# A change to a kernel

A Trainium2 kernel in Tile for eight cores. Each change is traced through the code before it is run; then its result is given, and at the end why.

## The inputs

From the reference program:

~~~python
D_MODEL = 1024
BATCH = 1
SEQ = 1024
DEPTH = 2
N_AB_LAYERS = (DEPTH + 1) // 2
N_C_LAYERS = DEPTH // 2
RG_WIDTH = D_MODEL
RG_BLOCKS = 8
RG_BLOCK_DIM = RG_WIDTH // RG_BLOCKS
RG_CONV = 4
RG_C = 8.0
HG_WIDTH = D_MODEL
HG_HEAD_DIM = 128
HG_HEADS = HG_WIDTH // HG_HEAD_DIM
HG_CHUNK = 64
AB_IN_WIDTH = 2 * RG_WIDTH + 4 * HG_WIDTH
AB_MIX_WIDTH = RG_WIDTH + HG_WIDTH
AB_SPLITS = [RG_WIDTH, 2 * RG_WIDTH, 2 * RG_WIDTH + HG_WIDTH,
             2 * RG_WIDTH + 2 * HG_WIDTH, 2 * RG_WIDTH + 3 * HG_WIDTH]
RW_WIDTH = 2 * D_MODEL
RW_HEAD_DIM = 64
RW_HEADS = RW_WIDTH // RW_HEAD_DIM
RW_LORA = 64
RMS_EPS = 1e-6
GN_EPS = 64e-5
kernel_name = "hybrid_rglru_hgrn2_rwkv7_trunk"
_first_inputs = setup_float32
_narrow_inputs = setup_float32
~~~

The reference program's inputs, by name, type and shape, before any split over the cores:

~~~text
x: bfloat16 [1, 1024, 1024]
ab_norm_g: bfloat16 [1, 1024]
ab_w_in: bfloat16 [1, 1024, 6144]
rg_conv_w: bfloat16 [1, 4, 1024]
rg_conv_b: bfloat16 [1, 1024]
rg_w_a: bfloat16 [1, 8, 128, 128]
rg_b_a: bfloat16 [1, 1024]
rg_w_x: bfloat16 [1, 8, 128, 128]
rg_b_x: bfloat16 [1, 1024]
rg_lambda: bfloat16 [1, 1024]
hg_lb_logits: bfloat16 [2, 1024]
hg_norm_g: bfloat16 [1, 128]
ab_w_out: bfloat16 [1, 2048, 1024]
c_norm_g: bfloat16 [1, 1024]
c_mu: bfloat16 [1, 6, 1024]
c_w_r: bfloat16 [1, 1024, 2048]
c_w_k: bfloat16 [1, 1024, 2048]
c_w_v: bfloat16 [1, 1024, 2048]
c_w_g: bfloat16 [1, 1024, 2048]
c_w0: bfloat16 [1, 2048]
c_w1: bfloat16 [1, 1024, 64]
c_w2: bfloat16 [1, 64, 2048]
c_a0: bfloat16 [1, 2048]
c_a1: bfloat16 [1, 1024, 64]
c_a2: bfloat16 [1, 64, 2048]
c_k_k: bfloat16 [1, 2048]
c_k_a: bfloat16 [1, 2048]
c_r_k: bfloat16 [1, 32, 64]
c_lnx_g: bfloat16 [1, 2048]
c_lnx_b: bfloat16 [1, 2048]
c_w_o: bfloat16 [1, 2048, 1024]
final_g: bfloat16 [1024]
~~~

## The kernel

This version passes the check below. Parts that the changes do not touch are left out, as marked.

~~~python
import math
from contextlib import ExitStack
from concourse import bass, mybir
from concourse import masks as cmasks
from concourse.libnrt import (
    TRN2_NUM_CORES_PER_NODE,
    PhysicalAddress,
    get_dma_mask_from_physical,
    logical_to_physical_core_id,
)
BF = mybir.dt.bfloat16
F32 = mybir.dt.float32
AF = mybir.ActivationFunctionType
OP = mybir.AluOpType
G8 = [list(range(8))]
AX = ("core_a", "core_b", "hbm")
W = 130
NEG = -math.exp(-0.5)
SLOTS = [1, 2, 4, 3, 5, 6, 7]
def input_shard_spec():
    return {
        "rg_conv_w": (None, None, AX),
# ... lines 23 to 43 left out
PA = [
# ... lines 45 to 52 left out
PB = [
# ... lines 54 to 68 left out
            phys = [logical_to_physical_core_id(first + r, arm.node_id_4, trn_type="TRN2") for r in range(8)]
            masks = [get_dma_mask_from_physical(ph, phys[0]) for ph in phys]
            pa = PhysicalAddress.from_phys(phys[0], node_id=arm.node_id_4)
            if rank == 0:
                cc.wait_entry_barrier(synchronizes=[dst[:]])
                for r in SLOTS:
                    cc.wait_inc(cc.sems[r - 1], bin(masks[r]).count("1"), acquire=[dst[:, r]])
            else:
                cc.remote_dma(
                    dst[:, rank, :],
                    src[:],
                    remote_sem=cc.sems[rank - 1],
                    pid=pa.pnc,
                    routing_id=pa.rid,
                    dma_engine_mask=masks[rank],
                )
def flat_rows(ap, n):
    nd = len(ap.shape)
    f = ap[tuple(slice(None) for _ in range(nd))].flatten()
    return f.rearrange("(r f) -> r f", r=n)
def kernel(tc, ins, outs):
    nc = tc.nc
    V, S, P, T = nc.vector, nc.scalar, nc.gpsimd, nc.tensor
    pid = nc.partition_id()
    E = mybir.EngineType
    CORE3 = {E.Activation, E.DVE, E.PE, E.Pool}
    def mm(out, lhsT, rhs, start=True, stop=True):
        T.matmul(out, lhsT, rhs, start=start, stop=stop, skip_group_check=True)
    def act(out, in_, func, bias=None, scale=1.0, accum_out=None):
        kw = {}
        if bias is not None:
            kw["bias"] = bias
        if accum_out is not None:
            kw["accum_out"] = accum_out
        S.activation(out, in_, func, scale=scale, **kw)
    def ln_exp():
        S.preload_act_table_set("natural_log_exp_and_others")
    def exp_tanh():
        S.preload_act_table_set("exp_and_others")
    def warm(ps, src, n):
        for _ in range(n):
            mm(ps, ident[:], src)
    def flat(x):
        return x.rearrange("p a b -> p (a b)")
    def blk(x):
        return x.rearrange("p (c t) -> p c t", c=8)
    def blk4(x):
        return x.rearrange("p (c t) -> p c t", c=4)
    def a2a(out, in_, pattern, after=None):
        with tc.collective(replica_groups=G8, shared_outs=[out], sems=1) as cc:
            (recv,) = cc.sems
            inc = cc.remote_dma_broadcast_einops(out, in_, remote_sem=recv, **pattern)
            if after is not None:
                after()
            cc.wait_inc(recv, inc, acquire=[out])
    AG = dict(repeat="R p a f -> S p a R f")
    H = [slice(0, 512), slice(512, 1024)]
    HB = [slice(0, 4), slice(4, 8)]
    st_all = ExitStack()
    with st_all:
        cp = st_all.enter_context(tc.sbuf_pool(name="const", bufs=1))
        rp = st_all.enter_context(tc.sbuf_pool(name="rlong", bufs=1, side="right"))
        wg_ = st_all.enter_context(tc.sbuf_pool(name="wg", bufs=1))
        hstk, wstk, ostk = ExitStack(), ExitStack(), ExitStack()
        hp = hstk.enter_context(tc.sbuf_pool(name="hp", bufs=1, side="right"))
        wp = wstk.enter_context(tc.sbuf_pool(name="wts", bufs=1))
        wop = ostk.enter_context(tc.sbuf_pool(name="wop", bufs=1))
        ident = cp.tile([128, 128], BF, name="ident")
        prowA = cp.tile([128, 128], BF, name="prowA")
        prowB = cp.tile([128, 128], BF, name="prowB")
        eps = cp.tile([128, 6], F32, name="eps")
        wrk = [wp.tile([128, 8, 256], BF, name=f"wrk{i}") for i in range(3)]
        wrk.append(wg_.tile([128, 8, 256], BF, name="wrk3"))
        lora1 = wp.tile([128, 8, 128], BF, name="lora1")
        lora2 = wp.tile([128, 256], BF, name="lora2")
        wab = wp.tile([128, 2, 128], BF, name="wab")
        wout = wop.tile([128, 16, 1024], BF, name="wout")
        xown = hp.tile([128, 1024], BF, name="xown")
        xh = hp.tile([8, 1024], BF, name="xh")
        esel = hp.tile([8, W], BF, name="esel")
        ish = hp.tile([128, W], BF, name="ish")
        yg = hp.tile([128, 2, 8, W], BF, name="yg")
        DM = hp.tile([128, 32, 128], BF, name="DM")
        DI = {2: 0, 1: 8, 4: 16, 0: 24}
        hT = rp.tile([128, 8, W], BF, name="hT")
        lT = rp.tile([128, 8, 128], BF, name="lT")
        xig = rp.tile([128, 8, 128], BF, name="xig")
        GG = [rp.tile([128, 8], F32, name=f"GG{p}") for p in range(2)]
        hc = rp.tile([128, 16], F32, name="hc")
        m2 = cp.tile([128, 256], BF, name="m2")
        mL = cp.tile([128, 128], BF, name="mL")
        ones = cp.tile([128, 128], BF, name="ones")
        obd = cp.tile([128, 128], BF, name="obd")
        obdh = cp.tile([128, 128], BF, name="obdh")
        cbd = cp.tile([128, 128], BF, name="cbd")
        bdm = cp.tile([128, 2, 128], BF, name="bdm")
        idp = cp.tile([128, 64], BF, name="idp")
        esrc = cp.tile([8, 9], BF, name="esrc")
        PC = {}
        npar = [0, 0]
        for s_, lst in enumerate((PA, PB)):
            for name, n in lst:
                PC[name] = (s_, npar[s_])
                npar[s_] += n
        pcols = [cp.tile([128, npar[s_]], F32, name=f"pcol{s_}") for s_ in range(2)]
        def col(name, i=0, n=1):
            s_, o = PC[name]
            return pcols[s_][:, o + i : o + i + n]
        def diag(out, cols, n):
            P.affine_select(
                out=out,
                in_=cols.unsqueeze(2).broadcast_to([128, n, 128]),
                compare_op=OP.is_equal,
                fill=0.0,
                base=0,
                pattern=[[0, n], [-1, 128]],
                channel_multiplier=1,
            )
        lwstk, hpstk = ExitStack(), ExitStack()
        hph = hpstk.enter_context(tc.psum_pool(name="hph", bufs=1))
        with lwstk:
            lw = lwstk.enter_context(tc.sbuf_pool(name="l1w", bufs=1))
            win = [lw.tile([128, 8, 128], BF, name=f"win{j}") for j in range(6)]
            xnT = lw.tile([128, 8, 8, 128], BF, name="xnT")
            def ldw(j):
                nc.sync.dma_start(
                    out=win[j][:],
                    in_=ins["ab_w_in"][0, :, bass.ds(pid * 128 + j * 1024, 128)].rearrange("(k p) f -> p k f", p=128),
                )
            with (
                tc.sbuf_pool(name="xp", bufs=1) as xp,
                tc.psum_pool(name="xpt", bufs=2) as xps,
                tc.manual_schedule(engines={E.Activation, E.DVE, E.PE, E.Pool, E.SP}),
            ):
                gbc = xp.tile([128, 1024], BF, name="gbc")
                xn = xp.tile([128, 1024], BF, name="xn")
                xo = xp.tile([128, 8, 128], BF, name="xo")
                nc.sync.dma_start(out=xown[:], in_=ins["x"][0, bass.ds(pid * 128, 128), :])
                nc.sync.dma_start(out=gbc[:], in_=ins["ab_norm_g"][0:1, :].broadcast_to([128, 1024]))
                cmasks.make_identity(nc, ident[:])
                P.memset(esrc[:], 0.0)
                P.tensor_copy(esrc[:, 1:9], ident[0:8, 0:8])
                P.memset(esel[:], 0.0)
                P.memset(prowA[:], 0.0)
                for i, v in enumerate((1e-6, 64e-5, 1.0, 1e-18, -math.log(2.0), 0.0)):
                    P.memset(eps[:, i : i + 1], v)
                ln_exp()
# ... lines 216 to 230 left out
                ss = xp.tile([128, 1], F32, name="ss")
                rs = xp.tile([128, 1], F32, name="rs")
                junk = xp.tile([128, 1024], BF, name="junk")
# ... lines 234 to 236 left out
                tps = [xps.tile([128, 4, 128], BF, name="xps") for _ in range(2)]
# ... lines 238 to 243 left out
                wps = xps.tile([128, 512], F32, name="wps")
# ... lines 245 to 247 left out
                def later():
                    P.memset(win[1][0:1, 0, 0:1], 0.0)
# ... lines 250 to 255 left out
                for k in range(4):
# ... lines 257 to 259 left out
                    )
                nc.sync.dma_start(out=lora1[:, :, 0:64], in_=ins["c_w1"][0].rearrange("(k p) f -> p k f", p=128))
                nc.sync.dma_start(out=lora1[:, :, 64:128], in_=ins["c_a1"][0].rearrange("(k p) f -> p k f", p=128))
                nc.sync.dma_start(out=lora2[0:64, :], in_=ins["c_w2"][0])
                nc.sync.dma_start(out=lora2[64:128, :], in_=ins["c_a2"][0])
# ... lines 265 to 277 left out
            hps = [hph.tile([128, 3, W], F32, name=f"hps{i}") for i in range(3)]
            def hview(d):
                return hps[d // 3][:, d % 3, :]
            def hmix(c):
                for d in range(8):
                    for R_ in range(8):
                        mm(hview(d), wout[:, c * 8 + R_, d * 128 : d * 128 + 128], yg[:, c, R_, :], start=False, stop=(R_ == 7 and c == 1))
# ... lines 285 to 288 left out
            ):
                def pt(shape=None, dt=F32):
                    return pp.tile(shape or [128, 512], dt, name="pp")
# ... lines 292 to 294 left out
                dg = lp.tile([128, 4, 128], BF, name="dg")
                diag(dg[:], col("rg_conv_w", 0, 4), 4)
                sc = lp.tile([128, 16], F32, name="sc")
# ... lines 298 to 300 left out
                act(sc[:, 1:2], sc[:, 1:2], AF.Ln, bias=eps[:, 2:3])
                V.tensor_scalar(sc[:, 2:3], lam, -1.0, 0.0, OP.mult, OP.max)
                V.tensor_tensor(sc[:, 6:7], col("hg_lb_logits", 0), col("hg_lb_logits", 1), OP.subtract)
                exp_tanh()
# ... lines 305 to 314 left out
                def proj(j, n):
                    ps = pt()
                    for k in range(8):
                        mm(ps[:], win[j][:, k, :], flat(xnT[:, k])[:, H[n]], start=(k == 0), stop=(k == 7))
                    return ps
# ... lines 320 to 323 left out
                thf = lp.tile([128, 1024], F32, name="thf")
# ... lines 325 to 327 left out
                lf = lp.tile([128, 1024], F32, name="lf")
                ln_exp()
                act(lf[:], thf[:], AF.Ln, scale=sc[:, 8:9], bias=sc[:, 10:11])
                xa = lp.tile([128, 1028], BF, name="xa")
                P.memset(xa[:, 0:4], 0.0)
                ys = lp.tile([128, 2, 8, W], BF, name="ys")
                P.memset(ys[:, :, :, 0:2], 0.0)
                st = lp.tile([128, 8, 128], BF, name="st")
                P.memset(st[:, 0, :], 0.0)
                kf = lp.tile([128, 1024], F32, name="kf")
                cum = lp.tile([128, 1024], F32, name="cum")
# ... lines 339 to 351 left out
                sga = lp.tile([128, 1024], BF, name="sga")
                sgb = lp.tile([128, 1024], BF, name="sgb")
                def silu(dst, n, ps):
                    sg = lp.tile([128, 512], F32, name="sg", tag="sgrr", bufs=2)
                    act(sg[:], ps[:], AF.Tanh, scale=0.5)
                    V.scalar_tensor_tensor(dst[:, H[n]], sg[:], 1.0, ps[:], OP.add, OP.mult)
                xc = lp.tile([128, 1024], BF, name="xc")
# ... lines 359 to 363 left out
                cumn = lp.tile([128, 8, 128], F32, name="cumn")
                cb = blk(cum[:])
                V.tensor_tensor(cumn[:], cb, cb[:, :, 63:64].broadcast_to([128, 8, 128]), OP.subtract)
                gg = lp.tile([128, 8], F32, name="gg")
# ... lines 368 to 370 left out
                thr = lp.tile([128, 1024], F32, name="thr")
                thi = lp.tile([128, 1024], BF, name="thi")
# ... lines 373 to 379 left out
                ep = lp.tile([128, 8, 128], F32, name="ep")
                en = lp.tile([128, 8, 128], F32, name="en")
                tl = lp.tile([128, 1024], F32, name="tl")
                a = lp.tile([128, 1024], F32, name="a", tag="cum")
                asq = lp.tile([128, 1024], F32, name="asq", tag="lf")
                gx = lp.tile([128, 1024], F32, name="gx", tag="thf")
# ... lines 386 to 390 left out
                ki = lp.tile([128, 8, 128], BF, name="ki")
                ke = lp.tile([128, 7, 128], BF, name="ke")
# ... lines 393 to 395 left out
                qd = lp.tile([128, 8, 128], BF, name="qd")
# ... lines 397 to 404 left out
                vn = lp.tile([128, 8, 128], BF, name="vn")
# ... lines 406 to 412 left out
                ken = lp.tile([128, 7, 128], BF, name="ken")
# ... lines 414 to 418 left out
                sT = lp.tile([128, 8, 128], BF, name="sT")
# ... lines 420 to 426 left out
                hsf = lp.tile([128, 1024], F32, name="hsf", tag="lf")
# ... lines 428 to 455 left out
                for c4 in range(2):
                    o2 = lp.tile([128, 512], BF, name="o2", bufs=2)
# ... lines 458 to 460 left out
                    rr = lp.tile([128, 512], F32, name="rr", bufs=2)
# ... lines 462 to 465 left out
                for c4 in range(2):
                    t_ = lp.tile([128, 512], F32, name="t", tag="sgrr", bufs=2)
# ... lines 468 to 481 left out
        lo = hq.tile([128, 128], BF, name="lo")
        xi = {i: hq.tile([128, 8, 128], BF, name=f"xi{i}") for i in (3, 0, 2, 1, 4)}
        xi[5] = xig
        vstk, tstk = ExitStack(), ExitStack()
        XV = {}
        with tc.psum_pool(name="ph", bufs=1) as ph, tc.manual_schedule(engines=CORE3):
# ... lines 488 to 495 left out
            sps = ph.tile([128, 256], F32, name="sps")
            h2 = hq.tile([128, 8, W], BF, name="h2")
# ... lines 498 to 503 left out
            wps2 = ph.tile([128, 4, 128], F32, name="lerp", bufs=3)
            warm(flat(wps2[:]), wout[:, 0, 0:512], 10)
            rsb = hq.tile([128, W], F32, name="rsb")
# ... lines 507 to 509 left out
            u = hq.tile([128, 8, W], BF, name="u")
            dl = hq.tile([128, 8, 128], BF, name="dl")
# ... lines 512 to 515 left out
            def lerp(i, ns=(0, 1)):
                for n in ns:
                    ps = ph.tile([128, 4, 128], F32, name="lerp", bufs=3)
                    for d4 in range(4):
                        d = 4 * n + d4
                        mm(ps[:, d4, :], ident[:], u[:, d, 2:130], start=(d4 == 0), stop=False)
                        mm(ps[:, d4, :], DM[:, DI[i] + d, :], dl[:, d, :], start=False, stop=True)
                    (S.copy if n == 0 else V.tensor_copy)(xi[i][:, HB[n]], ps[:])
            def lerpv(i):
                for d in range(8):
                    V.scalar_tensor_tensor(xi[i][:, d, :], dl[:, d, :], col("c_mu", i * 8 + d), u[:, d, 2:130], OP.mult, OP.add)
# ... lines 527 to 531 left out
            XV[2] = vpb.tile([128, 8, 8, 128], BF, name="xv2")
            XV[0] = vp.tile([128, 8, 8, 128], BF, name="xv0")
            XV[3] = vp.tile([128, 8, 8, 128], BF, name="xv3")
            with tc.collective(replica_groups=G8, shared_outs=[XV[2][:], lT[:], XV[0][:], XV[3][:]], sems=5) as cc:
                incs = {}
                def send(i, out, in_, pattern):
                    incs[i] = cc.remote_dma_broadcast_einops(out, in_, remote_sem=cc.sems[i], **pattern)
                def recv(i, out):
                    cc.wait_inc(cc.sems[i], incs[i], acquire=[out])
# ... lines 541 to 545 left out
                for d in range(8):
                    mm(sps[:, 0:128], lora1[:, d, :], xi[1][:, d, :], start=(d == 0), stop=(d == 7))
                act(lo[0:64, :], sps[0:64, 0:128], AF.Tanh)
                for d in range(8):
                    mm(sps[:, 128:256], lora1[:, d, :], xi[4][:, d, :], start=(d == 0), stop=(d == 7))
                S.copy(lo[64:128, :], sps[64:128, 128:256])
                recv(0, XV[2][:, HB[0]])
# ... lines 553 to 569 left out
        XV[5] = vgp.tile([128, 8, 8, 128], BF, name="xv5")
        el = st_all.enter_context(tc.sbuf_pool(name="el", bufs=1, side="right", reuse_waits="tile"))
        gate = el.tile([128, 2, 1024], BF, name="gate")
        rk = el.tile([128, 2, 1024], BF, name="rk")
        AR = [el.tile([128, 8, 2, 128], BF, name=f"AR{p}") for p in range(2)]
        NB = [el.tile([128, 8, 128], BF, name=f"NB{p}") for p in range(2)]
        KI = [el.tile([128, 8, 128], BF, name=f"KI{p}") for p in range(2)]
        bonv = rk
        VP = el.tile([128, 8, 2, 3, 64], BF, name="VP")
# ... lines 579 to 582 left out
        def proj2(ps, wi, p, xv, n):
            for k in range(8):
                mm(ps[:], wrk[wi][:, k, p * 128 : p * 128 + 128], flat(xv[:, k])[:, H[n]], start=(k == 0), stop=(k == 7))
        def pt2():
            return pp.tile([128, 512], F32, name="pp2")
        def both(name, shape):
            return {(n, p): (tpb if n == 0 else tp).tile(shape, BF, name=f"{name}{n}{p}") for n in range(2) for p in range(2)}
# ... lines 590 to 595 left out
        def kmm(n, p, ks):
            if ks[0] == 0:
                kps[(n, p)] = pt2()
            ps = kps[(n, p)]
            for k in ks:
                mm(ps[:], wrk[0][:, k, p * 128 : p * 128 + 128], flat(XV[2][:, k])[:, H[n]], start=(k == 0), stop=(k == 7))
        def kcopy(n, p):
            S.copy(kr[n, p][:], kps[(n, p)][:])
        def kev(n, p):
            V.tensor_scalar(kk0[n, p][:], kr[n, p][:], col("c_k_k", p), None, OP.mult)
            ksq = tp.tile([128, 512], BF, name="ksq", bufs=2)
            V.tensor_tensor(ksq[:], kk0[n, p][:], kk0[n, p][:], OP.mult)
            return ksq
        def rinv(n, p, ps):
            rl = tp.tile([128, 512], F32, name="rl", bufs=1)
            act(rl[:], ps, AF.Ln)
            act(ri[n, p][:], rl[:], AF.Exp, scale=-0.5)
# ... lines 613 to 615 left out
        def lora_w():
            for p in range(2):
                t_ = tp.tile([128, 1025], F32, name="th", bufs=2)
                V.memset(t_[:, 0:1], 0.0)
                for n in range(2):
                    ps = pt2()
                    mm(ps[:], lora2[0:64, p * 128 : p * 128 + 128], lTf[0:64, H[n]])
                    act(t_[:, 1 + 512 * n : 513 + 512 * n], ps[:], AF.Tanh, bias=hc[:, p : p + 1], scale=0.5)
                th.append(t_)
        def lora_a():
            for n in range(2):
                for p in range(2):
                    ps = pt2()
                    mm(ps[:], lora2[64:128, p * 128 : p * 128 + 128], lTf[64:128, H[n]])
                    act(tha[n, p][:], ps[:], AF.Tanh, bias=hc[:, 2 + p : 3 + p], scale=0.5)
        def wpart(n, p):
# ... lines 632 to 636 left out
            def fa():
                V.tensor_tensor_scan(
                    cum[:, o_ + 1 : o_ + 513],
                    ones[:, 0:1].broadcast_to([128, 512]),
                    cum[:, o_ + 1 : o_ + 513],
                    0.0 if n == 0 else cum[:, 512:513],
                    OP.add,
                    OP.add,
                )
            def fb():
                cb = blk4(cum[:, o_ : o_ + 512])
                mid = cb[:, :, 64:65]
                cn = tp.tile([128, 4, 129], F32, name="cn", bufs=2)
                V.tensor_tensor(cn[:, :, 0:128], cb, mid.broadcast_to([128, 4, 128]), OP.subtract)
                V.tensor_tensor(cn[:, :, 128:129], blk4(cum[:, o_ + 1 : o_ + 513])[:, :, 127:128], mid, OP.subtract)
                ca = blk(cum[:, 0:1024])
                V.tensor_tensor(GG[p][:, g_].unsqueeze(2), ca[:, g1, 64:65], ca[:, g_, 64:65], OP.subtract)
                d_["cn"] = cn
            def fc():
                cn = d_["cn"]
                act(Wp[n, p][:], cn[:], AF.Exp, scale=0.5 * NEG)
                act(Wn[n, p][:], cn[:, :, 1:129], AF.Exp, scale=-0.5 * NEG)
                act(GG[p][:, g_], GG[p][:, g_], AF.Exp, scale=0.5 * NEG)
            return [fa, fb, fc]
        def kpart(n, p):
            hn = H[n]
            d_ = {}
            def f1():
                kk = tp.tile([128, 512], BF, name="kk", bufs=1)
                V.scalar_tensor_tensor(kk[:], ri[n, p][:], 1e12, kk0[n, p][:], OP.min, OP.mult)
                d_["kk"] = kk
            def f2():
                kk = d_["kk"]
                nb = tp.tile([128, 512], BF, name="nb", bufs=1)
                V.tensor_scalar(nb[:], tha[n, p][:], -0.5, -0.5, OP.mult, OP.add)
                V.tensor_tensor(nb[:], nb[:], kk[:], OP.mult)
                V.tensor_tensor(NB[p][:, HB[n]], blk4(nb[:]), Wn[n, p][:], OP.mult)
                V.tensor_tensor(AR[p][:, HB[n], 0, :], blk4(kk[:]), Wp[n, p][:, :, 0:128], OP.mult)
            def f3():
                kaf = tp.tile([128, 512], BF, name="kaf", bufs=2)
                V.tensor_scalar(kaf[:], tha[n, p][:], hc[:, 4 + p : 5 + p], hc[:, 6 + p : 7 + p], OP.mult, OP.add)
                V.tensor_tensor(kaf[:], kr[n, p][:], kaf[:], OP.mult)
                V.tensor_tensor(KI[p][:, HB[n]], blk4(kaf[:]), Wn[n, p][:], OP.mult)
                d_["kaf"] = kaf
            def f4():
                V.tensor_tensor(rk[:, p, hn], rk[:, p, hn], d_["kaf"][:], OP.mult)
            return [f1, f2, f3, f4]
        def vpart(ps, c):
            for j in range(2):
                for k in range(8):
                    mm(ps[:, j, :], XV[3][:, k, c + j, :], wrk[2][:, k, :], start=(j == 0 and k == 0), stop=(k == 7))
            for j in range(2):
                S.copy(VP[:, c + j, :, 0:3:2, :], ps[:, j, :].rearrange("p (a h v) -> p a h v", a=2, h=2))
        def run(fs_):
            for f in fs_:
                f()
# ... lines 693 to 712 left out
        for p in range(2):
            kcopy(1, p)
        kq = [kpart(0, p) for p in range(2)]
        run(kq[0][0:2] + kq[1][0:2])
        rps = [pt2() for _ in range(2)]
        for p in range(2):
            proj2(rps[p], 1, p, XV[0], 0)
        for p in range(2):
            V.tensor_tensor(AR[p][:, HB[0], 1, :], blk4(rps[p][:]), Wp[0, p][:, :, 1:129], OP.mult)
            act(rk[:, p, H[0]], rps[p][:], AF.Copy, scale=col("c_r_k", p))
        for p in range(2):
            run(kq[p][2:4])
        for c in (0, 2):
            vpart(pp.tile([128, 2, 256], F32, name="pp2"), c)
        pstk.close()
        tstk.close()
        wo2 = st_all.enter_context(tc.sbuf_pool(name="wo2", bufs=1, side="right"))
        oT = wo2.tile([128, 2, 8, 128], BF, name="oT")
        yT = wo2.tile([128, 2, 1024], BF, name="yT")
        NPQ = 3
        PQ = [[wo2.tile([128, 2, 2, 128], BF, name=f"PQ{i}{h}") for h in range(2)] for i in range(NPQ)]
        for i in range(NPQ):
            for h in range(2):
                P.memset(PQ[i][h][:], 0.0)
        St = wo2.tile([128, 2, 2, 128], BF, name="St")
        P.memset(St[:, 0], 0.0)
        late = {}
        def load_late():
            vstk.close()
            wstk.close()
            wo3 = st_all.enter_context(tc.sbuf_pool(name="wo3", bufs=1))
            wo = wo3.tile([128, 16, 1024], BF, name="wo")
            for k in range(4):
                nc.sync.dma_start(
                    out=wo[:, 4 * k : 4 * k + 4, :],
                    in_=ins["c_w_o"][0, 512 * k : 512 * k + 512, :].rearrange("(k p) f -> p k f", p=128),
                )
            fgb = wo3.tile([128, 1024], BF, name="fgb")
            nc.sync.dma_start(out=fgb[:], in_=ins["final_g"][:].unsqueeze(0).broadcast_to([128, 1024]))
            og = wo3.tile([128, 2, 8, 128], BF, name="og")
            fin = wo3.tile([128, 8, 1024], BF, name="fin_")
            late.update(pool=wo3, wo=wo, fgb=fgb, og=og, fin=fin)
        with (
            tc.sbuf_pool(name="ck", bufs=3, side="right") as ck,
            tc.psum_pool(name="pr", bufs=3) as prp,
            tc.psum_pool(name="ps", bufs=5) as psp,
            tc.manual_schedule(engines=CORE3),
        ):
            B = [dict() for _ in range(8)]
            m2b = m2[:].unsqueeze(1).broadcast_to([128, 2, 256])
            mLb = mL[:].unsqueeze(1).broadcast_to([128, 2, 128])
            load = [0.0, 0.0]
            def pick(n):
                ca, cd = 50 + n * 0.84, 65 + n * 1.04
                if load[0] + ca <= load[1] + cd:
                    load[0] += ca
                    return 0
                load[1] += cd
                return 1
            def ev(out, in_, n):
                (S.copy if pick(n) == 0 else V.tensor_copy)(out, in_)
            def dve(n):
                load[1] += 65 + n * 1.04
            def hs(h):
                return slice(h * 64, h * 64 + 64)
            def vwin(c, p, h):
                return VP[:, c, p, h : h + 2, :].rearrange("p a b -> p (a b)")
            def pre(c):
                b = B[c]
                def s12(h, which):
                    def f():
                        key = "M1" if which == 0 else "M2"
                        if key not in b:
                            b[key] = ck.tile([128, 2, 2, 256], BF, name=key, bufs=5)
                        src = NB if which == 0 else KI
                        s = psp.tile([128, 2, 256], F32, name="ps")
                        for p in range(2):
                            mm(s[:, p, :], src[p][hs(h), c, :], AR[p][hs(h), c].rearrange("p a b -> p (a b)"), start=(p == 0))
                        dst = b[key][:, :, h]
                        if pick(512) == 0:
                            S.copy(dst, s[:])
                            P.affine_select(
                                out=dst.rearrange("p a (q t) -> p a q t", q=2),
                                in_=dst.rearrange("p a (q t) -> p a q t", q=2),
                                compare_op=OP.is_ge,
                                fill=0.0,
                                base=-1,
                                pattern=[[0, 2], [1, 2], [1, 128]],
                                channel_multiplier=-1,
                            )
                        else:
                            V.tensor_tensor(dst, s[:], m2b, OP.mult)
                    return f
                def s3(h):
                    def f():
                        if "X" not in b:
                            b["X"] = ck.tile([128, 2, 2, 128], BF, name="X", bufs=5)
                        s = psp.tile([128, 2, 128], F32, name="ps")
                        for p in range(2):
                            mm(s[:, p, :], AR[p][hs(h), c, 0, :], NB[p][hs(h), c, :], start=(p == 0))
                        V.tensor_tensor(b["X"][:, :, h], s[:], mLb, OP.mult)
                        dve(256)
                    return f
                def dgf():
                    b["dg"] = ck.tile([128, 2, 128], BF, name="dg", bufs=5)
                    for p in range(2):
                        diag(b["dg"][:, p : p + 1, :], GG[p][:, c : c + 1], 1)
                def bkf():
                    b["BK"] = ck.tile([128, 2, 2, 128], BF, name="BK", bufs=5)
                    s = psp.tile([128, 2, 2, 128], F32, name="ps")
                    for p in range(2):
                        mm(s[:, p, 0, :], NB[p][:, c, :], b["dg"][:, p, :], start=(p == 0))
                        mm(s[:, p, 1, :], KI[p][:, c, :], b["dg"][:, p, :], start=False)
                    ev(b["BK"][:], s[:], 512)
                return [s12(0, 0), s3(0), s12(1, 0), s3(1), s12(0, 1), s12(1, 1)], ([bkf] if c < 7 else []), dgf
            GB = [(p, h, b_, slice(64 * b_, 64 * b_ + 64)) for p in range(2) for h in range(2) for b_ in range(2)]
            def xq(b, p, h, r):
                return b["SQ"][r, 0, 2 * p + h, :] if "SQ" in b else b["X"][r, p, h, r]
            def xtq(b, p, h, r):
                return b["SQ"][r, 1, 2 * p + h, :] if "SQ" in b else b["M1"][r, p, h, r]
            def level_a(c, lev):
                b = B[c]
                if lev < 5:
                    s = psp.tile([128, 2, 4, 64], F32, name="ps")
                    for p, h, b_, r in GB:
                        mm(s[r, 0, 2 * p + h, :], xtq(b, p, h, r), xq(b, p, h, r), start=(p == 0 and h == 0))
                    if lev < 4:
                        for p, h, b_, r in GB:
                            mm(s[r, 1, 2 * p + h, :], xq(b, p, h, r), xtq(b, p, h, r), start=False)
                    SQ = ck.tile([128, 2, 4, 64], BF, name="SQ", bufs=9)
                    if lev < 4:
                        ev(SQ[:], s[:], 512)
                    else:
                        ev(SQ[:, 0], s[:, 0], 256)
                    b["SQn"] = SQ
                elif lev == 5:
                    R = psp.tile([128, 2, 2, 128], F32, name="ps")
                    for p in range(2):
                        mm(R[:, p, :, 0:64], AR[p][:, c, 0, :], ident[:], start=(p == 0), stop=False)
                    for p in range(2):
                        for h in range(2):
                            mm(R[:, p, h, 64:128], b["M2"][:, p, h, 0:128], VP[:, c, p, 2 * h, :], start=False)
                    b["Rs"] = ck.tile([128, 2, 2, 128], BF, name="Rs", bufs=4)
                    ev(b["Rs"][:], R[:], 512)
                else:
                    top, bot = slice(0, 64), slice(64, 128)
                    L, Rs = b["TT"], b["Rs"]
                    Y = psp.tile([128, 2, 2, 128], F32, name="ps")
                    G = psp.tile([128, 4, 64], F32, name="ps")
                    for p in range(2):
                        for h in range(2):
                            g = 2 * p + h
                            mm(Y[top, p, h, :], L[top, g, :], Rs[top, p, h, :], start=(g == 0))
                            mm(G[top, g, :], b["X"][bot, p, h, top], L[bot, g, :], start=(g == 0))
                    ev(Rs[top], Y[top], 512)
                    ev(L[top], G[top], 256)
                    b["Y"] = Y
            def level_b(c, lev):
                b = B[c]
                if lev < 6:
                    if lev == 0:
                        b["T"] = prp.tile([128, 4, 64], F32, name="T")
                    T_ = b["T"]
                    for p, h, b_, r in GB:
                        if lev == 0:
                            mm(T_[r, 2 * p + h, :], ident[r, r], idp[r, :], start=(p == 0 and h == 0), stop=False)
                        mm(T_[r, 2 * p + h, :], xq(b, p, h, r), idp[r, :] if lev == 0 else b["TT"][r, 2 * p + h, :], start=False, stop=(lev == 5))
                    TT = ck.tile([128, 4, 64], BF, name="TT", bufs=8)
                    ev(TT[:], T_[:], 256)
                    b["TT"] = TT
                    if lev < 5:
                        b["SQ"] = b["SQn"]
                else:
                    L, Rs, Y = b["TT"], b["Rs"], b["Y"]
                    bot = slice(64, 128)
                    for p in range(2):
                        for h in range(2):
                            mm(Y[bot, p, h, :], L[:, 2 * p + h, :], Rs[:, p, h, :], start=(p == 0 and h == 0))
                    pq_ = PQ[c % NPQ]
                    b["PQ"] = pq_
                    for h in range(2):
                        ev(pq_[h][:, :, :, h * 64 : h * 64 + 64], Y[:, :, h].rearrange("p a (b d) -> p a b d", b=2), 256)
            def post(c):
                b = B[c]
                def zf():
                    pq_ = b["PQ"]
                    z = psp.tile([128, 2, 128], F32, name="ps")
                    for p in range(2):
                        for h in range(2):
                            mm(z[:, p, :], pq_[h][:, p, 0, :], b["M1"][:, p, h, 128:256], start=(h == 0), stop=(h == 1))
                    b["Z"] = ck.tile([128, 2, 128], BF, name="Z")
                    for p in range(2):
                        V.tensor_tensor(b["Z"][:, p], z[:, p], AR[p][:, c, 1, :], OP.add)
                        dve(128)
                def mf():
                    pq_ = b["PQ"]
                    mt = psp.tile([128, 2, 128], F32, name="ps")
                    for p in range(2):
                        for h in range(2):
                            mm(mt[:, p, h * 64 : h * 64 + 64], pq_[h][:, p, 0, :], b["BK"][:, p, 0, h * 64 : h * 64 + 64], start=(p == 0 and h == 0), stop=True)
                    b["MT"] = ck.tile([128, 2, 128], BF, name="MT")
                    V.tensor_tensor(b["MT"][:], mt[:], b["dg"][:], OP.add)
                    dve(256)
                def sf():
                    pq_ = b["PQ"]
                    s_ = St[:, c % 2]
                    if c < 7:
                        sn = psp.tile([128, 2, 128], F32, name="ps")
                        for p in range(2):
                            for h in range(2):
                                mm(sn[:, p, hs(h)], b["BK"][:, p, 1, :], VP[:, c, p, 2 * h, :], start=(h == 0), stop=False)
                                mm(sn[:, p, hs(h)], b["BK"][:, p, 0, :], pq_[h][:, p, 1, hs(h)], start=False, stop=False)
                            mm(sn[:, p, :], b["MT"][:, p, :], s_[:, p, :], start=False, stop=True)
                        V.tensor_tensor(St[:, (c + 1) % 2], sn[:], bdm[:], OP.mult)
                        dve(256)
                def yf():
                    pq_ = b["PQ"]
                    s_ = St[:, c % 2]
                    y = psp.tile([128, 2, 128], F32, name="ps")
                    for p in range(2):
                        for h in range(2):
                            mm(y[:, p, :], vwin(c, p, h), b["M2"][:, p, h, 128:256], start=(h == 0), stop=False)
                            mm(y[:, p, :], pq_[h][:, p, 1, :], b["M1"][:, p, h, 128:256], start=False, stop=False)
                        mm(y[:, p, :], s_[:, p, :], b["Z"][:, p, :], start=False, stop=True)
                    ev(yT[:, :, c * 128 : c * 128 + 128], y[:], 256)
                return ([mf, zf, sf, yf]) if c < 7 else [zf, yf]
            def gpart(p, n):
                d_ = {}
                def f(j):
                    def g_():
                        if j == 0:
                            d_["ps"] = psp.tile([128, 512], F32, name="ps")
                        ps = d_["ps"]
                        for k in range(2 * j, 2 * j + 2):
                            mm(ps[:], wrk[3][:, k, p * 128 : p * 128 + 128], flat(XV[5][:, k])[:, H[n]], start=(k == 0), stop=(k == 7))
                        if j == 3:
                            sg = late["pool"].tile([128, 512], F32, name="sg", bufs=1)
                            act(sg[:], ps[:], AF.Tanh, scale=0.5)
                            load[0] += 478
                            V.scalar_tensor_tensor(gate[:, p, H[n]], sg[:], 1.0, ps[:], OP.add, OP.mult)
                            dve(512)
                    return g_
                return [f(j) for j in range(4)]
            def bonus(p, n):
                d_ = {}
                def fa():
                    vt_ps = psp.tile([128, 4, 128], F32, name="ps")
                    for c4 in range(4):
                        c = 4 * n + c4
                        mm(vt_ps[:, c4, :], vwin(c, p, 0), ident[:], start=(c4 == 0), stop=False)
                        mm(vt_ps[:, c4, :], vwin(c, p, 1), ident[:], start=False, stop=True)
                    d_["vt"] = late["pool"].tile([128, 512], BF, name="vt", bufs=2)
                    ev(d_["vt"][:], flat(vt_ps[:]), 512)
                def fb():
                    ps2 = psp.tile([128, 512], F32, name="ps")
                    mm(ps2[:], obdh[:], rk[:, p, H[n]])
                    V.tensor_tensor(bonv[:, p, H[n]], ps2[:], d_["vt"][:], OP.mult)
                    dve(512)
                return [fa, fb]
            def gn(c0, nc_):
# ... lines 973 to 975 left out
                def fa():
                    yc = psp.tile([128, 2, w_], F32, name="ps")
                    for p in range(2):
                        mm(yc[:, p, :], cbd[:], yT[:, p, sl], start=(p == 0))
                    y2 = late["pool"].tile([128, 2, w_], BF, name="y2", bufs=1)
                    act(y2[:], yc[:], AF.Square)
                    load[0] += 478
                    d_.update(yc=yc, y2=y2)
                def fb():
                    vs = psp.tile([128, 2 * w_], F32, name="ps")
                    mm(vs[:], obd[:], flat(d_["y2"][:]))
                    rl = late["pool"].tile([128, 2, w_], F32, name="rlg", bufs=1)
                    act(flat(rl[:]), vs[:], AF.Ln, scale=1.0 / 64, bias=eps[:, 1:2])
                    act(rl[:], rl[:], AF.Exp, scale=-0.5)
                    load[0] += 1000
                    yn = late["pool"].tile([128, 2, w_], BF, name="yn", bufs=1)
                    V.tensor_tensor(yn[:], d_["yc"][:], rl[:], OP.mult)
                    dve(512)
                    d_["yn"] = yn
                def fc():
                    yn = d_["yn"]
                    for p in range(2):
                        V.tensor_scalar(yn[:, p], yn[:, p], hc[:, 8 + p : 9 + p], hc[:, 10 + p : 11 + p], OP.mult, OP.add)
                    V.tensor_tensor(yn[:], yn[:], bonv[:, :, sl], OP.add)
                    V.tensor_tensor(oT[:, :, c0 : c0 + nc_, :], yn[:].rearrange("p a (b c) -> p a b c", b=nc_), gate[:, :, sl].rearrange("p a (b c) -> p a b c", b=nc_), OP.mult)
                    load[1] += 1200
                return [fa, fb, fc]
            start = [0, 2, 4, 6, 9, 11, 13, 15]
            queue = []
            def put(fs_, step):
                queue.extend((step * 6, f) for f in fs_)
# ... lines 1007 to 1009 left out
            def vlate(c):
                d_ = {}
                def f(j):
                    def g_():
                        if j == 0:
                            d_["ps"] = psp.tile([128, 2, 256], F32, name="ps")
                        ps = d_["ps"]
                        for k in range(4 * (j % 2), 4 * (j % 2) + 4):
                            mm(ps[:, j // 2, :], XV[3][:, k, c + j // 2, :], wrk[2][:, k, :], start=(j == 0 and k == 0), stop=(k == 7))
                        if j == 3:
                            for i in range(2):
                                S.copy(VP[:, c + i, :, 0:3:2, :], ps[:, i, :].rearrange("p (a h v) -> p a h v", a=2, h=2))
                                load[0] += 264
                    return g_
                return [f(j) for j in range(4)]
            def dl_(f, ns_a, ns_d):
                def g_():
                    load[0] += ns_a
                    load[1] += ns_d
                    f()
                return g_
            def kpre(p):
                d_ = {}
                def fa():
                    d_["ksq"] = kev(1, p)
                def fb():
                    ps = psp.tile([128, 512], F32, name="ps")
                    mm(ps[:], obd[:], d_["ksq"][:])
                    rinv(1, p, ps[:])
                return [dl_(fa, 0, 600), dl_(fb, 1000, 0)]
            kp = [[dl_(f, 0, w_) for f, w_ in zip(kpart(1, p), (600, 1200, 1000, 335))] for p in range(2)]
            kr_ = [kpre(p) for p in range(2)]
            ww = [[dl_(f, a_, b_) for f, a_, b_ in zip(wpart(1, p), (0, 0, 1100), (1180, 800, 0))] for p in range(2)]
            for c in range(3):
                pres[c][2]()
            p2, p3 = pres[2][0], pres[3][0]
            put([ww[0][0], p2[0], ww[0][1], p2[1], kr_[0][0], p2[2], ww[0][2], p2[3], kr_[0][1], p2[4], ww[1][0], p2[5], kr_[1][0]], start[2] - 1)
            put([ww[1][1]] + pres[0][1] + [kr_[1][1], ww[1][2]] + pres[1][1] + p3, start[3] - 1)
            def rlate(p):
                d_ = {}
                def f(j):
                    def g_():
                        if j == 0:
                            d_["ps"] = psp.tile([128, 512], F32, name="ps")
                        ps = d_["ps"]
                        for k in range(2 * j, 2 * j + 2):
                            mm(ps[:], wrk[1][:, k, p * 128 : p * 128 + 128], flat(XV[0][:, k])[:, H[1]], start=(k == 0), stop=(k == 7))
                        if j == 3:
                            act(rk[:, p, H[1]], ps[:], AF.Copy, scale=col("c_r_k", p))
                            V.tensor_tensor(AR[p][:, HB[1], 1, :], blk4(ps[:]), Wp[1, p][:, :, 1:129], OP.mult)
                            load[0] += 571
                            dve(512)
                    return g_
                return [f(j) for j in range(4)]
            def inter(a_, b_):
                n_ = [((i + 0.5) / len(x), k, f) for k, x in enumerate((a_, b_)) for i, f in enumerate(x)]
                return [f for _, _, f in sorted(n_, key=lambda t: t[:2])]
            rl0, rl1 = rlate(0), rlate(1)
            put(inter(kp[0][0:3] + kp[1][0:3], vlate(4) + rl0), start[4] - 2)
            put(rl1[0:2] + [kp[0][3], pres[3][2]] + rl1[2:4] + [kp[1][3], pres[4][2]], start[4] - 2)
            put(pres[4][0] + pres[2][1], start[4] - 1)
            put(inter(vlate(6), [pres[5][2]] + pres[5][0] + pres[3][1]), start[5] - 1)
            gs = gpart(0, 0) + gpart(1, 0) + gpart(0, 1) + gpart(1, 1)
            put([load_late, exp_tanh] + inter(gs, pres[4][1] + [pres[6][2]] + pres[6][0]) + [ln_exp], start[6] - 1)
            ba, bb = bonus(0, 0), bonus(1, 0)
            put([ba[0], bb[0], pres[5][1][0], ba[1], bb[1], lambda: enable(0)], start[7] - 1)
            put(pres[7][0], start[7] - 1)
            bc, bd = bonus(0, 1), bonus(1, 1)
            put([bc[0], bd[0], pres[6][1][0], bc[1], bd[1], lambda: enable(1)], start[7] + 2)
            nstep = start[7] + 7
            done = [0]
            q1 = []
            last1 = [-99]
            posted, enabled = set(), set()
            groups = [(0, 2), (2, 2), (4, 2), (6, 1)]
            def try_gn():
                while groups:
                    c0, n_ = groups[0]
                    if (c0 + n_ - 1) in posted and (c0 // 4) in enabled:
                        groups.pop(0)
                        fa, fb, fc = gn(c0, n_)
                        q1.extend([(1, fa), (3, fb), (3, fc)])
                    else:
                        return
            def enable(n):
                enabled.add(n)
                try_gn()
            def pop(pos):
                if q1 and pos - last1[0] >= q1[0][0]:
                    last1[0] = pos
                    q1.pop(0)[1]()
                cnt, best = 0, 0
                for dl_, _ in queue:
                    cnt += 1
                    left = max(1, dl_ - pos)
                    best = max(best, -(-cnt // left))
                for _ in range(best):
                    if queue:
                        queue.pop(0)[1]()
            for step in range(nstep):
                act_c = [c for c in range(8) if start[c] <= step < start[c] + 7]
                pos = step * 6
                for c in act_c:
                    level_a(c, step - start[c])
                    level_b(c, step - start[c])
                for i, c in enumerate(act_c):
                    pop(pos + 2 * i)
                    pop(pos + 2 * i + 1)
                    if step == start[c] + 6:
                        fs_ = post(c)
                        q1.extend(zip((1, 1, 2, 1) if c < 7 else (1, 2), fs_))
                        posted.add(c)
                        try_gn()
            for _, f in queue:
                f()
            for _, f in q1:
                f()
            assert not groups
            for f in gn(7, 1):
                f()
        wo, fgb, og = late["wo"], late["fgb"], late["og"]
        fin_ = late["fin"]
        a2a(og[:], oT[:], dict(rearrange="R p c S f -> S p c R f"))
        with (
            tc.psum_pool(name="po", bufs=1) as po,
            tc.sbuf_pool(name="fin", bufs=1) as fp,
            tc.manual_schedule(engines=CORE3),
        ):
            fo = [po.tile([128, 512], F32, name=f"fo{n}") for n in range(2)]
            fs = fp.tile([128, 2], F32, name="fs")
            mine = fp.tile([128, 1024], BF, name="mine")
            for n in range(2):
                for d in range(4):
                    mm(fo[n][:, d * 128 : d * 128 + 128], hT[:, n * 4 + d, 2:W], ident[:], start=(d == 0), stop=False)
            wps = po.tile([128, 512], F32, name="wps")
            warm(wps[:], wo[:, 0, 0:512], 10)
            for n in range(2):
                for R in range(8):
                    for p in range(2):
                        mm(fo[n][:], og[:, p, R, :], wo[:, 2 * R + p, H[n]], start=False, stop=(R == 7 and p == 1))
                jk = fp.tile([128, 512], BF, name="jk", bufs=2)
                act(jk[:], fo[n][:], AF.Square, accum_out=fs[:, n : n + 1])
            f1 = fp.tile([128, 1], F32, name="f1")
            V.tensor_tensor(f1[:], fs[:, 0:1], fs[:, 1:2], OP.add)
            f2 = fp.tile([128, 1], F32, name="f2")
            act(f2[:], f1[:], AF.Ln, scale=1.0 / 1024, bias=eps[:, 0:1])
            act(f2[:], f2[:], AF.Exp, scale=-0.5)
            for n in range(2):
                V.scalar_tensor_tensor(mine[:, H[n]], fo[n][:], f2[:], fgb[:, H[n]], OP.mult, OP.mult)
            rows = outs[0][0].rearrange("(r p) f -> p r f", p=128)
            nc.sync.dma_start(out=rows[:, 0], in_=mine[:])
            gather0(tc, fin_, mine)
            with tc.If(pid == 0):
                for r in SLOTS:
                    nc.sync.dma_start(out=rows[:, r], in_=fin_[:, r])
~~~

## The check

Each version is built for the chip and then run in the instruction-level simulator with its race detector on. The run must end, and the outputs must be finite and agree with the reference within bounds. A version can fail by a data race, a semaphore race, a deadlock, NaN or inf, wrong values, a read of memory that it has not written, or a refusal by the build. The simulator fills memory that was never written with NaN and refuses most reads of bytes that still belong to an earlier tile. Tile gives a tile its slot at its first write; tiles of one tag take their slots in the order in which the code first writes them, while other ready work may be reordered; a deadlock over slots is found when the kernel is built.

## Change 1, to the kernel above

~~~diff
--- before.py
+++ after.py
@@ -1109,6 +1109,8 @@
             for step in range(nstep):
                 act_c = [c for c in range(8) if start[c] <= step < start[c] + 7]
                 pos = step * 6
+                top_ = max(load)
+                load[:] = [max(l_, top_ - 400) for l_ in load]
                 for c in act_c:
                     level_a(c, step - start[c])
                     level_b(c, step - start[c])
~~~

### Trace

1. The diff has one hunk, at the head of `for step in range(nstep):`. It adds `top_ = max(load)` and `load[:] = [max(l_, top_ - 400) for l_ in load]`. It touches the two-element Python list `load`, read by `pick`. It issues no instruction and alters no tile, tag, bank, semaphore or shape directly.

2. Names. `load = [0.0, 0.0]` is made once in the same function, and `pick`, `dve`, `dl_` and others mutate it by index. Does the slice assignment make a second list that the closures miss? `load[:] =` writes into the same object, so they see it. `top_` and `l_` occur nowhere else in the printed code; `top` in `level_a` is a different local. The right side is built fully before the store, and `top_` is computed once.

3. Arithmetic. With [0, 0], `top_ - 400` is -400 and nothing changes. In step 0, if nothing was charged earlier (the lines that build `pres` are left out), `ev(SQ[:], s[:], 512)` compares 480 with 597 and takes ACT; `ev(TT[:], T_[:], 256)` compares 745 with 331 and takes DVE. In a middle step, take [5000, 4000]: the clamp gives [5000, 4600]. The first 512 pick compares 5480 with 5197 and takes DVE; the second compares 5480 with 5794 and takes ACT, where the old list had 5480 against 5194 and took DVE. In the last step, 21, the same rule applies. The lists grow finitely and never become NaN. The effect is therefore which of ACT or DVE some evacuations use and, in `s12`, whether Pool's `affine_select` follows.

4. `ev` targets. Can each one run on either engine? `S.copy` and `V.tensor_copy` receive the same `out` and `in_`: fp32 PSUM in, bf16 SBUF out, for `SQ`, `TT`, `Rs`, `L[top]`, `PQ`, `BK`, `yT` and `vt`. The widest pattern is `Y[:, :, h].rearrange("p a (b d) -> p a b d", b=2)`, with partitions plus three free dims on both sides. The PSUM page of the Trainium skill lets both engines read PSUM, and no output here is a narrow PSUM write. Nothing becomes illegal.

5. `s12` has two unequal branches. Do they compute the same values? ACT copies, then Pool's `affine_select` keeps -1 - partition + q + t >= 0: t > partition for q = 0, t >= partition for q = 1. DVE multiplies by `m2b`. The fill of `m2` is left out, but each of the 32 `s12` calls chooses its branch from the accumulated costs, so `m2` has to be that mask for either choice to be meaningful. The Pool operands are SBUF, so its lack of PSUM access does not matter. Each Pool core reads and writes its own partitions in place. The copy-to-select and select-to-matmul orders come from Tile's tracked dependencies on `b[key]`.

6. PSUM banks. Could a flipped choice put ACT and DVE on one bank together? The two `PQ` evacuations read `Y[:, :, h]` of one bank, and one may be ACT and the other DVE. Both access the single tile `Y`, and Tile orders same-bank accesses of two engines within a tensor by the semaphores it generates. `Y[top]` is read before the matmuls into `Y[bot]` are issued, which is the same tracked tensor. Collision is closed by that tracking, not by the choice of engine.

7. Slots. Does the choice move a first write relative to another of the same tag? `psp`, `prp` and `ck` tiles are created and written in code order, and `pop` uses `queue`, `q1` and `pos`, none of which reads `load`. So the list of callbacks per step, the order of tags and the count of live tiles are identical. With `manual_schedule(engines=CORE3)` each listed engine follows code order. Moving an evacuation to the other queue keeps every dependency pointing to earlier code, so no cycle appears.

8. Activation tables. Extra copies may fall between `exp_tanh` and `ln_exp`. The ScalarE page says copy is filler in every set, so a copy is right whichever set is active.

9. Values. Both evacuations round fp32 to bf16 once. The masked scores enter `V.tensor_tensor(dst, s[:], m2b, OP.mult)`; could a product overflow and turn 0 × inf into NaN? The lines that fill `cum` are partly left out, but `cn` is measured from the chunk's midpoint, which keeps both factors' exponents to half a chunk. The branch also meets the same scores that `s3` always masks by multiplication for `AR` and `NB`.

10. Weighing: no fault found. The riskiest altered access is the in-place mask on Pool after an ACT copy in `s12`, closed by the dependency on `dst`. The change redistributes work between engines, so timing moves and results should agree. The remaining doubt is in the left-out lines. The forecast is a pass.

Verdict before the run: it passes the check (chance of passing: 95 in 100).

### Result

The version deadlocked.

~~~text
concourse.bass_interp.DeadlockException: Deadlock detected!
Tile M1_2364 (needed by I-2368, InstTensorCopy from kernel.py::793) is waiting for a slot of tag 'M1' (without tag= or offset=, a tile's tag is its name) of pool 'ck' (bufs=5); all of that tag's slots are held by M1_1349, M1_1427, M1_1656, M1_1922, M1_2088.
Tile ps_2470 (needed by I-2471, InstMatmult from kernel.py::96) is waiting for a slot of tag 'ps' (without tag= or offset=, a tile's tag is its name) of pool 'ps' (bufs=5); all of that tag's slots are held by ps_2361, ps_2365, ps_2384, ps_2403, ps_2432.
If the tiles on a line above must be live at the same time, raise bufs= for their tag or give some of them another tag.
Core 0, ins I-2369, InstTensorScalarAffineSelect from kernel.py::794 deadlocked waiting for instruction I-2368, InstTensorCopy from kernel.py::793 to complete in instruction I-2369
Core 0, ins I-2392, InstTensorCopy from kernel.py::773 deadlocked waiting for instruction I-2368, InstTensorCopy from kernel.py::793 to start in instruction I-2392
Core 0, ins I-2421, InstTensorCopy from kernel.py::773 deadlocked waiting for instruction I-2392, InstTensorCopy from kernel.py::773 to start in instruction I-2421
Core 0, ins I-2450, InstTensorCopy from kernel.py::773 deadlocked waiting for instruction I-2421, InstTensorCopy from kernel.py::773 to start in instruction I-2450
Core 0, ins I-2472, InstMatmult from kernel.py::96 deadlocked waiting for instruction I-2471, InstMatmult from kernel.py::96 to start in instruction I-2472
Core 0, ins I-2473, InstMatmult from kernel.py::96 deadlocked waiting for instruction I-2472, InstMatmult from kernel.py::96 to start in instruction I-2473
Core 0, ins I-2477, InstMatmult from kernel.py::96 deadlocked waiting for instruction I-2475, Ins
~~~

## Why change 1 failed

Another version passed the same check. Against the failing version:

~~~diff
--- before.py
+++ after.py
@@ -139,7 +139,7 @@
         eps = cp.tile([128, 6], F32, name="eps")
         wrk = [wp.tile([128, 8, 256], BF, name=f"wrk{i}") for i in range(3)]
         wrk.append(wg_.tile([128, 8, 256], BF, name="wrk3"))
-        lora1 = wp.tile([128, 8, 128], BF, name="lora1")
+        lora1 = hp.tile([128, 8, 128], BF, name="lora1")
         lora2 = wp.tile([128, 256], BF, name="lora2")
         wab = wp.tile([128, 2, 128], BF, name="wab")
         wout = wop.tile([128, 16, 1024], BF, name="wout")
@@ -783,7 +783,7 @@
                     def f():
                         key = "M1" if which == 0 else "M2"
                         if key not in b:
-                            b[key] = ck.tile([128, 2, 2, 256], BF, name=key, bufs=5)
+                            b[key] = ck.tile([128, 2, 2, 256], BF, name=key, bufs=6)
                         src = NB if which == 0 else KI
                         s = psp.tile([128, 2, 256], F32, name="ps")
                         for p in range(2):
@@ -839,7 +839,7 @@
                     if lev < 4:
                         for p, h, b_, r in GB:
                             mm(s[r, 1, 2 * p + h, :], xq(b, p, h, r), xtq(b, p, h, r), start=False)
-                    SQ = ck.tile([128, 2, 4, 64], BF, name="SQ", bufs=9)
+                    SQ = ck.tile([128, 2, 4, 64], BF, name="SQ", bufs=8)
                     if lev < 4:
                         ev(SQ[:], s[:], 512)
                     else:
@@ -877,7 +877,7 @@
                         if lev == 0:
                             mm(T_[r, 2 * p + h, :], ident[r, r], idp[r, :], start=(p == 0 and h == 0), stop=False)
                         mm(T_[r, 2 * p + h, :], xq(b, p, h, r), idp[r, :] if lev == 0 else b["TT"][r, 2 * p + h, :], start=False, stop=(lev == 5))
-                    TT = ck.tile([128, 4, 64], BF, name="TT", bufs=8)
+                    TT = ck.tile([128, 4, 64], BF, name="TT", bufs=7)
                     ev(TT[:], T_[:], 256)
                     b["TT"] = TT
                     if lev < 5:
~~~

The cycle is in slots and can be read off the ids. `M1_2364` directly follows `ps_2361` and two matmuls. That is a `gpart` piece with j = 0, followed in `inter(gs, ...)` by chunk 6's `s12(0, 0)`. `put` queues the `s12` pieces in chunk order and `yf(0)` comes earlier in the code, so the five held M1 tiles are those of chunks 1 to 5. The oldest is freed only by `yf(1)`, which reads `b["M1"][:, p, h, 128:256]` later in the code.

The ids after I-2369 fit `sf(1)`, a `gpart` piece, and step 9's levels. Level 5 gives `ps_2384` with its `ev` I-2392. Two squarings give `ps_2403` with I-2421 and `ps_2432` with I-2450. `ps_2470` is then `y` in `yf(1)`. The clamp changed `pick`, and the M1 copy I-2368 and all three `ev` copies sit on one in-order queue, ACT. I-2368 waits for `yf(1)`, and the three copies wait behind it. `ps_2365` and their three banks stay full, and `ps_2361` is unfinished until j = 3. PE therefore stops at I-2471, the first matmul of `yf(1)`.

The deciding rule comes from the message and the check: a tile takes its slot at its first write. Before the change, a different `pick` split kept these copies from all queueing behind the blocked write; its load values are not printed.

`bufs=6` for M1 lets chunk 6 write without `yf(1)`. This cures the cycle.

On a chip. The build stops while the instructions are being ordered, so no program exists and nothing reaches a chip.

The trace in hindsight. Step 7 went wrong: "Moving an evacuation to the other queue keeps every dependency pointing to earlier code, so no cycle appears". Slot order within a tag was indeed unchanged. But a first write into a full tag depends on the last access to one of the tiles that hold its slots, and that access, here `yf(1)`'s read, may come later in the code.

The printed code shows the pressure. `bufs=5` for M1 has to serve eight chunks. `queue` pulls `pres[6][0]` ahead of its deadline, while `q1` spaces a chunk's post as `(1, 1, 2, 1)`, with `yf` last. Five `ps` slots have to carry PE as far as `yf`. The step never asked which engine would stall at chunk 6's M1, the seventh made and the sixth live at once, or which copies follow it there.

Step 3's arithmetic holds. Its conclusion, that the change moves some evacuations between ACT and DVE and, in `s12`, decides whether Pool's `affine_select` follows, was taken as harmless. Steps 5, 6 and 8 are not contradicted by the run, which never got that far. Step 10 carried step 7's error into its forecast: it named the mask after the ACT copy as the riskiest access, where the fault was the copy's own first write.

To carry over. When a change moves evacuations between in-order queues, find each first write into a full tag whose freeing read comes later in the code. Then check that the copies needed to reach that read do not queue behind the write.
